# A change to a kernel

A Trainium2 kernel in Tile. Each change is traced through the code before it is run; then its result is given, and at the end why.

## The inputs

From the reference program:

~~~python
D_MODEL = 2048
BATCH = 1
SEQ = 256
DEPTH = 1
CHUNK = 64
Q_BLOCK = 128
N_MEM = 256
EPS = 1e-6
ROPE_THETA = 500000.0
FOX_HEADS = 8
FOX_DIM = 128
FOX_W = FOX_HEADS * FOX_DIM
DIFF_HEADS = 4
DIFF_QK_DIM = 64
DIFF_V_DIM = 2 * DIFF_QK_DIM
DIFF_QK_W = DIFF_HEADS * 2 * DIFF_QK_DIM
DIFF_V_W = DIFF_HEADS * DIFF_V_DIM
ROPE_DIM = DIFF_QK_DIM // 4
MEM_HEADS = 4
MEM_DIM = 128
MEM_W = MEM_HEADS * MEM_DIM
D_FF = 5632
IN_SIZES = (FOX_W, FOX_W, FOX_W, FOX_HEADS, DIFF_QK_W, DIFF_QK_W, DIFF_V_W, MEM_W)
D_IN = sum(IN_SIZES)
kernel_name = 'hybrid_gated_fox_diffattn_macaron_block'
_drawn_inputs = setup_inputs
def setup_inputs(seed: int = 0) -> dict:
    key = jax.random.key(seed)
    ks = iter(jax.random.split(key, 48))
    L = DEPTH
    def nrm(shape, fan_in):
        return jax.random.normal(next(ks), shape, jnp.float32) * fan_in ** -0.5
    def gain(n):
        return 1.0 + 0.05 * jax.random.normal(next(ks), (L, n), jnp.float32)
    return {
        'x': jax.random.normal(next(ks), (BATCH, SEQ, D_MODEL), jnp.float32),
        'mem': jax.random.normal(next(ks), (BATCH, N_MEM, D_MODEL), jnp.float32),
        'ffn1_pre_g': gain(D_MODEL),
        'ffn1_w_gate': nrm((L, D_MODEL, D_FF), D_MODEL),
        'ffn1_w_up': nrm((L, D_MODEL, D_FF), D_MODEL),
        'ffn1_w_down': nrm((L, D_FF, D_MODEL), D_FF),
        'ffn1_post_g': gain(D_MODEL),
        'mix_pre_g': gain(D_MODEL),
        'w_in': nrm((L, D_MODEL, D_IN), D_MODEL),
        'fox_f_bias': jax.random.uniform(next(ks), (L, FOX_HEADS), jnp.float32, 1.0, 4.0),
        'diff_lambda_q1': 0.1 * jax.random.normal(next(ks), (L, DIFF_QK_DIM), jnp.float32),
        'diff_lambda_k1': 0.1 * jax.random.normal(next(ks), (L, DIFF_QK_DIM), jnp.float32),
        'diff_lambda_q2': 0.1 * jax.random.normal(next(ks), (L, DIFF_QK_DIM), jnp.float32),
        'diff_lambda_k2': 0.1 * jax.random.normal(next(ks), (L, DIFF_QK_DIM), jnp.float32),
        'diff_head_g': gain(DIFF_V_DIM),
        'mem_norm_g': gain(D_MODEL),
        'w_mem_kv': nrm((L, D_MODEL, 2 * MEM_W), D_MODEL),
        'w_branch_fox': nrm((L, FOX_W, D_MODEL), FOX_W),
        'w_branch_diff': nrm((L, DIFF_V_W, D_MODEL), DIFF_V_W),
        'w_branch_mem': nrm((L, MEM_W, D_MODEL), MEM_W),
        'w_merge_gate': nrm((L, D_MODEL, 3 * D_MODEL), D_MODEL),
        'b_merge_gate': 0.02 * jax.random.normal(next(ks), (L, 3 * D_MODEL), jnp.float32),
        'w_out': nrm((L, D_MODEL, D_MODEL), D_MODEL),
        'mix_post_g': gain(D_MODEL),
        'ffn2_pre_g': gain(D_MODEL),
        'ffn2_w_gate': nrm((L, D_MODEL, D_FF), D_MODEL),
        'ffn2_w_up': nrm((L, D_MODEL, D_FF), D_MODEL),
        'ffn2_w_down': nrm((L, D_FF, D_MODEL), D_FF),
        'ffn2_post_g': gain(D_MODEL),
    }
def setup_inputs(seed=0):
    import zlib
    import numpy as np
    out = dict(_drawn_inputs(seed))
    spreads = {}
    factors = {'diff_lambda_q1': 200.0,
     'mem_norm_g': 8.0,
     'b_merge_gate': 8.0,
     'ffn2_post_g': 3.466,
     'diff_lambda_q2': 64.0,
     'diff_lambda_k2': 64.0,
     'diff_head_g': 8.0,
     'fox_f_bias': 3.739}
    for name, (base, spread) in spreads.items():
        noise = np.random.default_rng([zlib.crc32(name.encode()), seed]).standard_normal(out[name].shape)
        drawn = base * np.exp(spread * noise) if base else spread * noise
        out[name] = __import__('jax').numpy.asarray(drawn.astype(out[name].dtype))
    for name, factor in factors.items():
        out[name] = (out[name] * factor).astype(out[name].dtype)
    return out
~~~

## The kernel

This version passes the check below. Parts that the changes do not touch are left out, as marked.

~~~python
import math
from contextlib import ExitStack
import concourse.bass as bass
import concourse.tile as tile
from concourse import mybir
from concourse._compat import with_exitstack
F32 = mybir.dt.float32
F32R = mybir.dt.float32r
BF16 = mybir.dt.bfloat16
AF = mybir.ActivationFunctionType
ALU = mybir.AluOpType
AX = mybir.AxisListType
PSUM = bass.MemoryType.PSUM
P = 128
D = 2048
S = 256
KT = D // P
FF = 5632
FT = FF // P
NB = 428
EPS = 1e-6
LAM_INIT = 0.8 - 0.6 * math.exp(-0.3 * 0)
NEG = -1e30
C_G1, C_GM, C_GMEM, C_G2, C_B, C_HG = 0, 16, 32, 48, 64, 112
N_COLS = 113
class Stream:
    def __init__(self, nc, raw_pool, split_pool, n_raw, n_split):
        self.nc = nc
        self.raw_pool, self.split_pool = raw_pool, split_pool
        self.raw_bufs, self.split_bufs = n_raw, n_split
        self.aps, self.plan, self.left = [], [], []
        self.raw, self.split = {}, {}
        self.loaded = self.done = self.pos = self.used = 0
        self.extra_pool = None
    def add(self, name, *aps, extra=()):
        n = len(self.aps)
        self.aps += aps
        self.left += [2] * len(aps)
        for half in range(2):
            for i in range(len(aps)):
                self.plan.append((name, n + i, half, half in extra))
    def new_raw(self):
        t = self.raw_pool.tile([P, D], F32, tag="raw", name="raw")
        self.raw[self.loaded] = t
        self.loaded += 1
        return t, self.aps[self.loaded - 1]
    def load(self):
        first = next((i for i, n in enumerate(self.left) if n), len(self.aps))
        while self.loaded < min(first + self.raw_bufs, len(self.aps)):
            t, ap = self.new_raw()
            self.nc.sync.dma_start(out=t[:, :ap.shape[-1]], in_=ap)
    def ahead(self, most=8):
        for _ in range(most):
            if self.done == len(self.plan):
                break
            _, r, half, extra = self.plan[self.done]
            if extra:
                if self.extra_pool is None:
                    break
                pool, tag = self.extra_pool, "x"
            else:
                if sum(not p[3] for p in self.plan[self.used:self.done]) == self.split_bufs:
                    break
                pool, tag = self.split_pool, ""
            self.load()
            w = self.aps[r].shape[-1] // 2
            src = self.raw[r][:, half * w:(half + 1) * w]
            hi = pool.tile([P, D // 2], F32R, tag="hi" + tag, name="hi")
            lo = pool.tile([P, D // 2], F32R, tag="lo" + tag, name="lo")
            n = 2 if self.done == 0 else 1
            for i in range(n):
                o = slice(i * w // n, (i + 1) * w // n)
                self.nc.scalar.copy(out=hi[:, o], in_=src[:, o])
                self.nc.vector.tensor_tensor(out=lo[:, o], in0=src[:, o], in1=hi[:, o].bitcast(F32), op=ALU.subtract)
            self.split[self.done] = (hi, lo)
            self.left[r] -= 1
            if not self.left[r]:
                del self.raw[r]
            self.done += 1
        self.load()
    def take(self, name, n=1):
        j = self.pos
        assert all(p[0] == name for p in self.plan[j:j + n]), (self.plan[j], name)
        self.ahead()
        self.pos += n
        return [self.split.pop(i) for i in range(j, j + n)]
    def release(self, n=1):
        self.used += n
        assert self.used <= self.pos
@with_exitstack
def tile_block(ctx, tc, x, mem, f1gu, f1d, wqk, wv, wmkv, wgate, wbr, wout, f2gu, f2d,
               cols, rows, lamv, fbias, cf, cb, rope, out):
    nc = tc.nc
    pers = ctx.enter_context(tc.tile_pool(name="pers", bufs=1, side="left"))
    rawp = ctx.enter_context(tc.tile_pool(name="rawp", bufs=3, side="left"))
    splitp = ctx.enter_context(tc.tile_pool(name="splitp", bufs=4, side="left"))
    small = ctx.enter_context(tc.tile_pool(name="small", bufs=4, side="left"))
    mmp = ctx.enter_context(tc.tile_pool(name="mmp", bufs=4, space=PSUM))
    trp = ctx.enter_context(tc.tile_pool(name="trp", bufs=2, space=PSUM))
    sp = ctx.enter_context(tc.tile_pool(name="sp", bufs=2, space=PSUM))
    x_sb = pers.tile([P, 2, D], F32, name="x_sb")
    colt = pers.tile([P, N_COLS], F32, name="colt")
    ident = pers.tile([P, P], F32, name="ident")
    mhalf = pers.tile([P, 1], F32, name="mhalf")
# ... lines 105 to 107 left out
    warm = small.tile([P, 1], F32, name="warm")
    nc.scalar.activation(out=warm, in_=mhalf, func=AF.Silu)
    st = Stream(nc, rawp, splitp, 3, 4)
# ... lines 111 to 136 left out
    class Fillers:
        def __init__(self, gap, most):
            self.gap, self.most, self.now, self.waiting, self.active = gap, most, 0, [], []
        def add(self, steps):
            self.waiting.append(list(steps))
        def __call__(self, drain=False):
            self.now += 1
            for u in self.active:
# ... lines 145 to 150 left out
            if self.waiting and len(self.active) < self.most:
                u = [self.now, self.waiting.pop(0)]
                u[1].pop(0)()
                if u[1]:
                    self.active.append(u)
        def left(self):
            return self.waiting or self.active
    fill = Fillers(3, 2)
    def mm_a(bank, w, kk, act, k, start, stop):
        hi, lo = w
        nc.tensor.matmul(bank, lhsT=hi[:, kk * P:(kk + 1) * P], rhs=act[:, k].rearrange("p s n -> p (s n)"),
                         start=start, stop=False)
        nc.tensor.matmul(bank[:, 0:S], lhsT=lo[:, kk * P:(kk + 1) * P], rhs=act[:, k, 0], start=False, stop=stop)
    def new_bank(name):
        return mmp.tile([P, 512], F32, tag="mm", name=name)
    def proj_a(name, act):
        bank = new_bank("mm_a")
        for half in range(2):
            w, = st.take(name)
            for kk in range(8):
                k = half * 8 + kk
                mm_a(bank, w, kk, act, k, k == 0, k == KT - 1)
            st.release()
            fill()
        return bank
    def proj_a2(name, act, inserts=()):
        banks = [new_bank("mm_a2") for _ in range(2)]
        inserts = dict(inserts)
        for half in range(2):
            ws = st.take(name, 2)
            for kk in range(8):
                k = half * 8 + kk
                inserts.get(k, lambda: None)()
                for i in range(2):
                    mm_a(banks[i], ws[i], kk, act, k, k == 0, k == KT - 1)
            st.release(2)
        return banks
    def mm_b(bank, piece, w, act, t, k0, start, stop):
        hi, lo = piece
        for kk in range(2):
            xh = act[:, k0 + kk, 0, t * P:(t + 1) * P]
            xl = act[:, k0 + kk, 1, t * P:(t + 1) * P]
            wh = hi[:, kk * w:(kk + 1) * w]
            wl = lo[:, kk * w:(kk + 1) * w]
            o = bank[:, 0:w]
            nc.tensor.matmul(o, lhsT=xh, rhs=wh, start=start and kk == 0, stop=False)
            nc.tensor.matmul(o, lhsT=xh, rhs=wl, start=False, stop=False)
            nc.tensor.matmul(o, lhsT=xl, rhs=wh, start=False, stop=stop and kk == 1)
    def proj_b(name, act, nk, w, banks=None, start=True, stop=True, lag=0, first_done=None, inserts=()):
        if banks is None:
            banks = [new_bank("mm_b") for _ in range(2)]
        pieces = nk // 2
        for i in range(pieces - lag):
            p, = st.take(name)
            for t in range(2):
                mm_b(banks[t], p, w, act, t, 2 * i, start and i == 0, stop and i == pieces - 1)
            st.release()
            fill()
        if lag:
            ws = st.take(name, lag)
            inserts = dict(inserts)
            for t in range(2):
                for j in range(lag):
                    i = pieces - lag + j
                    mm_b(banks[t], ws[j], w, act, t, 2 * i, start and i == 0, stop and i == pieces - 1)
                    if t == 1:
                        st.release()
                        inserts.get(j, lambda: None)()
                if t == 0:
                    first_done(banks[0])
        return banks
    def split_to(hi, lo, src, scale=None):
        if scale is None:
            nc.scalar.copy(out=hi, in_=src)
            nc.vector.tensor_tensor(out=lo, in0=src, in1=hi.bitcast(F32), op=ALU.subtract)
        else:
            nc.scalar.activation(out=hi, in_=src, func=AF.Copy, scale=scale)
            nc.vector.scalar_tensor_tensor(out=lo, in0=src, scalar=scale, in1=hi.bitcast(F32),
                                           op0=ALU.mult, op1=ALU.subtract)
    def rstd_of(acc, n, name, factor=1.0):
        f = factor ** -2
        ms = small.tile([P, 1], F32, tag="ms", name="ms_" + name)
        r = small.tile([P, 1], F32, tag="rstd", name="rstd_" + name, bufs=6)
        if acc.shape[-1] > 1:
            ssq = small.tile([P, 1], F32, tag="ssq", name="ssq_" + name)
            nc.vector.reduce_sum(out=ssq, in_=acc, axis=AX.X)
            acc = ssq
        nc.vector.tensor_scalar(out=ms, in0=acc, scalar1=f / n, scalar2=f * EPS, op0=ALU.mult, op1=ALU.add)
        nc.gpsimd.tensor_tensor(out=r, in0=ms, in1=mhalf, op=ALU.pow)
        return r
    def square_sum(acc, src):
        junk = small.tile([P, 512], BF16, tag="junk", name="junk", bufs=1)
        nc.scalar.activation(out=junk, in_=src, func=AF.Square, accum_out=acc)
    def chunk(src, t, c):
        return src[:, t, 512 * c:512 * (c + 1)]
    def token_rstd(src, t):
        acc = small.tile([P, 4], F32, tag="acc", name="acc")
        for c in range(4):
            square_sum(acc[:, c:c + 1], chunk(src, t, c))
        return rstd_of(acc, D, "tok")
    flip = [0]
    def transpose_to(dst, src, t, k0, gcol, pool):
        flip[0] ^= 1
        if flip[0]:
            tr = trp.tile([P, 4, P], F32, tag="tr", name="tr_h")
        else:
            tr = sp.tile([P, 4, P], F32, tag="s", name="tr_h2")
        tg = pool.tile([P, 4, P], F32, tag="tg", name="tg", bufs=2)
        for kk in range(4):
            nc.tensor.transpose(tr[:, kk], src[:, kk * P:(kk + 1) * P], ident)
        for kk in range(4):
            nc.scalar.activation(out=tg[:, kk], in_=tr[:, kk], func=AF.Copy, scale=colt[:, gcol + kk:gcol + kk + 1])
        hi = dst[:, k0:k0 + 4, 0, t * P:(t + 1) * P]
        lo = dst[:, k0:k0 + 4, 1, t * P:(t + 1) * P]
        nc.vector.tensor_copy(out=hi, in_=tg)
        nc.vector.tensor_tensor(out=lo, in0=tg, in1=hi.bitcast(F32), op=ALU.subtract)
    def chunk(src, t, c):
        return src[:, t, 512 * c:512 * (c + 1)]
    def token_rstd(src, t):
        acc = small.tile([P, 4], F32, tag="acc", name="acc")
        for c in range(4):
            square_sum(acc[:, c:c + 1], chunk(src, t, c))
        return rstd_of(acc, D, "tok")
    def row_of(rs, pool):
        tr = trp.tile([P, 512], F32, tag="tr", name="tr_row")
        for t in range(2):
            nc.tensor.matmul(tr[:, t * P:(t + 1) * P], lhsT=rs[t].to_broadcast([P, P]), rhs=ident,
                             start=True, stop=True)
        row = pool.tile([P, S], F32, name="rrow")
        nc.scalar.copy(out=row, in_=tr[:, 0:S])
        return row
    class PostProj:
        def __init__(self, name, act, nk, row, pool, factor):
            self.name, self.act, self.nk, self.row, self.pool, self.factor = name, act, nk, row, pool, factor
            self.fg = pool.tile([P, 2, D], F32, name="fg")
            self.acc = [small.tile([P, 4], F32, tag="acc", name="accp") for _ in range(2)]
            self.r = [None, None]
            self.g = {}
            self.load_g(0)
        def load_g(self, n):
            if n < 4:
                self.g[n] = self.pool.tile([P, 512], F32, tag="g", name="g_row", bufs=1)
                nc.scalar.dma_start(out=self.g[n], in_=rows[self.row:self.row + 1, 512 * n:512 * (n + 1)]
                                    .partition_broadcast(P)[:, 0])
        def evac(self, n, t, bank):
            nc.vector.tensor_tensor(out=chunk(self.fg, t, n), in0=bank, in1=self.g[n], op=ALU.mult)
            square_sum(self.acc[t][:, n:n + 1], bank)
        def body(self):
            for n in range(3):
                banks = proj_b(self.name, self.act, self.nk, 512)
                for t in range(2):
                    self.evac(n, t, banks[t])
                self.load_g(n + 1)
        def last(self, **kw):
            return proj_b(self.name, self.act, self.nk, 512, **kw)
        def scale(self, t, bank):
            self.evac(3, t, bank)
            self.r[t] = rstd_of(self.acc[t], D, "post", self.factor)
        def update(self, t, c):
            xs = chunk(x_sb, t, c)
            nc.vector.scalar_tensor_tensor(out=xs, in0=chunk(self.fg, t, c), scalar=self.r[t], in1=xs,
                                           op0=ALU.mult, op1=ALU.add)
    def lr_sum(dst, bank, tmp_pool, scale=1.0):
        left = tmp_pool.tile([P, S], F32, tag="left", name="left", bufs=2)
        nc.scalar.activation(out=left, in_=bank[:, 0:S], func=AF.Copy, scale=scale)
        if scale == 1.0:
            nc.vector.tensor_tensor(out=dst, in0=bank[:, S:2 * S], in1=left, op=ALU.add)
        else:
            nc.vector.scalar_tensor_tensor(out=dst, in0=bank[:, S:2 * S], scalar=scale, in1=left,
                                           op0=ALU.mult, op1=ALU.add)
    def times_row(dst, row):
        if row is not None:
            nc.vector.tensor_tensor(out=dst, in0=dst, in1=row, op=ALU.mult)
    def ffn_up(idx, hT, setup, inserts=()):
        for m in range(FT):
            bu = None
            if m == 0:
                bg, bu = proj_a2(f"gu{idx}", hT, inserts)
                row, tp, gh = setup()
            else:
                bg = proj_a(f"gate{idx}", hT)
            ga = tp.tile([P, S], F32, tag="ga", name="ga", bufs=1)
            lr_sum(ga, bg, tp)
            times_row(ga, row)
            sg = tp.tile([P, S], F32, tag="sg", name="sg", bufs=1)
            nc.scalar.activation(out=sg, in_=ga, func=AF.Silu)
            times_row(sg, row)
            if bu is None:
                bu = proj_a(f"up{idx}", hT)
            up = tp.tile([P, S], F32, tag="ga", name="up", bufs=1)
            lr_sum(up, bu, tp)
            nc.vector.tensor_tensor(out=up, in0=sg, in1=up, op=ALU.mult)
            split_to(gh[:, m, 0], gh[:, m, 1], up)
        return gh
    ya_stack, yb_stack = ExitStack(), ExitStack()
    h1_stack, g1_stack = ExitStack(), ExitStack()
    hpool = h1_stack.enter_context(tc.tile_pool(name="hT1", bufs=1, side="left", reuse_waits="tile"))
    tp1 = h1_stack.enter_context(tc.tile_pool(name="ft1", bufs=1, side="left", reuse_waits="tile"))
    gp1 = g1_stack.enter_context(tc.tile_pool(name="gh1", bufs=1, side="right", reuse_waits="tile"))
    hT1 = hpool.tile([P, KT, 2, S], F32R, name="hT1")
    gh1 = gp1.tile([P, FT, 2, S], F32R, name="gh1")
    def load_x(c):
        for t in range(2):
            nc.sync.dma_start(out=chunk(x_sb, t, c), in_=x[t * P:(t + 1) * P, 512 * c:512 * (c + 1)])
    (rg, ag), (ru, au) = st.new_raw(), st.new_raw()
    load_x(0)
    nc.sync.dma_start(out=rg[:, 0:1024], in_=ag[:, 0:1024])
# ... lines 358 to 361 left out
    nc.sync.dma_start(out=ru[:, 1024:2048], in_=au[:, 1024:2048])
    def x_in(c):
        for t in range(2):
            transpose_to(hT1, chunk(x_sb, t, c), t, 4 * c, C_G1 + 4 * c, tp1)
    x_in(0)
    st.ahead(2)
    def setup1():
        return row_of([token_rstd(x_sb, t) for t in range(2)], hpool), tp1, gh1
    ffn_up(1, hT1, setup1, {2: lambda: x_in(1), 6: lambda: x_in(2), 10: lambda: x_in(3)})
    h1_stack.close()
    yap = ya_stack.enter_context(tc.tile_pool(name="yap", bufs=1, side="left", reuse_waits="tile"))
    fg_stack = ExitStack()
    fgp = fg_stack.enter_context(tc.tile_pool(name="fg1", bufs=1, side="left", reuse_waits="tile"))
    mha = yap.tile([P, 8, 2, S], F32R, tag="y", name="mha")
    macc = [small.tile([P, 4], F32, name=f"macc{t}", bufs=1) for t in range(2)]
    order = [(c, t) for c in range(4) for t in range(2)]
    mem_c = {}
    def mem_load(i):
        if i < 8:
            c, t = order[i]
            mem_c[i] = fgp.tile([P, 512], F32, tag="mc", name="mem_c", bufs=2)
            nc.scalar.dma_start(out=mem_c[i], in_=mem[t * P:(t + 1) * P, 512 * c:512 * (c + 1)])
    def mem_turn(i, dst):
        c, t = order[i]
        m = mem_c.pop(i)
        transpose_to(dst, m, t, 4 * (c % 2), C_GMEM + 4 * c, fgp)
        square_sum(macc[t][:, c:c + 1], m)
        mem_load(i + 2)
    post1 = PostProj("down1", gh1, FT, 0, fgp, 0.5)
    mem_load(0)
    mem_load(1)
    for i in range(4):
        fill.add([lambda: None] * 2 + [lambda i=i: mem_turn(i, mha)])
    post1.body()
    banks = post1.last()
    for t in range(2):
        post1.scale(t, banks[t])
    g1_stack.close()
    mix = ExitStack()
    h2_stack = ExitStack()
    h2p = h2_stack.enter_context(tc.tile_pool(name="h2p", bufs=1, side="right", reuse_waits="tile"))
    ybp = yb_stack.enter_context(tc.tile_pool(name="ybp", bufs=1, side="right", reuse_waits="tile"))
    h2T = h2p.tile([P, KT, 2, S], F32R, tag="h", name="h2T")
    mhb = ybp.tile([P, 8, 2, S], F32R, tag="y", name="mhb")
    hr, mr = [], []
    def x1_step(c, t):
        post1.update(t, c)
        transpose_to(h2T, chunk(x_sb, t, c), t, 4 * c, C_GM + 4 * c, fgp)
    for i in range(4):
        fill.add([lambda i=i: mem_turn(4 + i, mhb)])
        fill.add([lambda i=i: x1_step(*order[i])])
    for i in range(4, 8):
        fill.add([lambda i=i: x1_step(*order[i])])
    for t in range(2):
        fill.add([lambda t=t: hr.append(token_rstd(x_sb, t))])
    fill.add([lambda: mr.extend(rstd_of(macc[t], D, "mem") for t in range(2))])
    kv = []
    for n in range(2):
        kv.append(proj_b("memkv", mha, 8, 512, stop=False))
    for n in range(2):
        proj_b("memkv", mhb, 8, 512, banks=kv[n], start=False)
    while fill.left():
        fill(drain=True)
    fg_stack.close()
    zp = mix.enter_context(tc.tile_pool(name="zp", bufs=2, side="left", reuse_waits="tile"))
    at_stack = ExitStack()
    ap = at_stack.enter_context(tc.tile_pool(name="ap", bufs=1, side="right", reuse_waits="tile"))
    wk = at_stack.enter_context(tc.tile_pool(name="wk", bufs=2, side="right", reuse_waits="tile"))
    mem_k = ap.tile([P, 4, S], F32, name="mem_k")
    mem_v = ap.tile([P, 2, 512], F32, name="mem_v")
    mk = [wk.tile([P, 512], F32, tag="dqk", name="mk", bufs=4) for _ in range(2)]
    for t in range(2):
        nc.vector.tensor_scalar(out=mem_v[:, t], in0=kv[0][t], scalar1=mr[t], scalar2=None, op0=ALU.mult)
        nc.vector.tensor_scalar(out=mk[t], in0=kv[1][t], scalar1=mr[t], scalar2=None, op0=ALU.mult)
    def memk_transpose(hp):
        tr = trp.tile([P, 2, 2, P], F32, tag="tr", name="tr_mk")
        for hh in range(2):
            for t in range(2):
                o = (2 * hp + hh) * P
                nc.tensor.transpose(tr[:, hh, t], mk[t][:, o:o + P], ident)
        nc.scalar.copy(out=mem_k[:, 2 * hp:2 * hp + 2].rearrange("p h n -> p (h n)"),
                       in_=tr.rearrange("p h t n -> p (h t n)"))
    for hp in range(2):
        fill.add([lambda hp=hp: memk_transpose(hp)])
    vv = ap.tile([P, 2, 1536], F32, name="vv")
    zf = ap.tile([P, 2, 8], F32, name="zf")
    qkd = ap.tile([P, 8, S], F32, name="qkd")
    cbt = ap.tile([P, 3 * P + 16], BF16, name="cbt")
    nc.scalar.dma_start(out=cbt, in_=cb)
    identb = cbt[:, 0:P]
    m_fox = cbt[:, P:2 * P]
    m_diff = cbt[:, 2 * P:3 * P]
    sel = cbt[0:96, 3 * P:3 * P + 8]
    nsel = cbt[0:96, 3 * P + 8:3 * P + 16]
    ropet = ap.tile([P, 2, 2, 8], F32, name="ropet")
    nc.scalar.dma_start(out=ropet, in_=rope)
    lamw = wk.tile([P, 512], F32, tag="pt", name="lamw")
    lamt = lamw[:, 0:256].rearrange("p (a n) -> p a n", a=4)
    nc.scalar.dma_start(out=lamt, in_=lamv.partition_broadcast(P))
    fbt = ap.tile([P, 8], F32, name="fbt")
    nc.scalar.dma_start(out=fbt, in_=fbias.partition_broadcast(P)[:, 0])
    lam = ap.tile([P, 1], F32, name="lam")
    def lambda_of():
        lt = lamw[:, 256:384].rearrange("p (a n) -> p a n", a=2)
        ld = wk.tile([P, 2], F32, tag="ld", name="ld", bufs=1)
        le = wk.tile([P, 2], F32, tag="le", name="le", bufs=1)
        for i in range(2):
            nc.vector.tensor_tensor(out=lt[:, i], in0=lamt[:, 2 * i], in1=lamt[:, 2 * i + 1], op=ALU.mult)
        nc.vector.reduce_sum(out=ld, in_=lt, axis=AX.X)
        nc.scalar.activation(out=le, in_=ld, func=AF.Exp)
        nc.vector.tensor_tensor(out=lam, in0=le[:, 0:1], in1=le[:, 1:2], op=ALU.subtract)
        nc.vector.tensor_scalar(out=lam, in0=lam, scalar1=LAM_INIT, scalar2=None, op0=ALU.add)
    dqk = [wk.tile([P, 512], F32, tag="dqk", name="dqk", bufs=4) for _ in range(4)]
# ... lines 475 to 479 left out
    def rope_apply(i):
        for t in range(2):
# ... lines 482 to 486 left out
            tw = wk.tile([P, 512], F32, tag="pt", name="rp")
# ... lines 488 to 492 left out
    def rope_transpose(i, hp):
        tr = trp.tile([P, 2, 2, P], F32, tag="tr", name="tr_d")
        for hh in range(2):
            for t in range(2):
                o = (2 * hp + hh) * P
                nc.tensor.transpose(tr[:, hh, t], dqk[2 * i + t][:, o:o + P], ident)
        dst = qkd[:, 4 * i + 2 * hp:4 * i + 2 * hp + 2].rearrange("p h n -> p (h n)")
        src = tr.rearrange("p h t n -> p (h t n)")
        if i == 0:
            nc.vector.tensor_scalar(out=dst, in0=src, scalar1=0.125, scalar2=None, op0=ALU.mult)
        else:
            nc.scalar.copy(out=dst, in_=src)
    f3 = ap.tile([96, S], BF16, name="f3")
    def forget_gate():
        d = {}
        def s1():
            utt = wk.tile([P, 512], F32, tag="pt", name="utt")
            nc.scalar.dma_start(out=utt, in_=cf[:, P:P + 2 * S])
            z = wk.tile([P, 2, 8], F32, tag="fz0", name="fz", bufs=1)
            a1 = wk.tile([P, 2, 8], F32, tag="fz1", name="fa", bufs=1)
            u = wk.tile([P, 2, 8], F32, tag="fz2", name="fu", bufs=1)
            w = wk.tile([P, 2, 8], F32, tag="fz3", name="fw", bufs=1)
            lw = wk.tile([P, 2, 8], F32, tag="fz4", name="flw", bufs=1)
            for t in range(2):
                nc.vector.tensor_tensor(out=z[:, t], in0=zf[:, t], in1=fbt, op=ALU.add)
            nc.vector.scalar_tensor_tensor(out=a1, in0=z, scalar=-1.0, in1=z, op0=ALU.mult, op1=ALU.max)
            nc.scalar.activation(out=u, in_=a1, func=AF.Exp, scale=-1.0)
            nc.vector.tensor_scalar(out=w, in0=u, scalar1=1.0, scalar2=None, op0=ALU.add)
            nc.scalar.activation(out=lw, in_=w, func=AF.Ln)
            nc.vector.scalar_tensor_tensor(out=u, in0=w, scalar=-1.0, in1=u, op0=ALU.add, op1=ALU.subtract)
            nc.vector.reciprocal(out=w, in_=w)
            nc.vector.tensor_tensor(out=u, in0=u, in1=w, op=ALU.mult)
            nc.vector.tensor_tensor(out=lw, in0=lw, in1=u, op=ALU.subtract)
            nc.vector.tensor_scalar(out=z, in0=z, scalar1=0.0, scalar2=None, op0=ALU.min)
            lf = wk.tile([P, 2, 96], F32, tag="lf", name="lf", bufs=1)
            nc.vector.memset(lf, 0.0)
            for r in range(3):
                nc.vector.tensor_tensor(out=lf[:, :, 32 * r:32 * r + 8], in0=z, in1=lw, op=ALU.subtract)
            d["ut"], d["lf"] = utt.rearrange("p (a n) -> p a n", a=2), lf
        def s2():
            ps = trp.tile([P, 512], F32, tag="tr", name="fps")
            for t in range(2):
                nc.tensor.matmul(ps[0:96, 0:S], lhsT=d["lf"][:, t], rhs=d["ut"][:, t], start=(t == 0), stop=(t == 1))
            ff = wk.tile([P, S], F32, tag="e", name="ff", bufs=8)[0:96]
            nc.vector.tensor_copy(out=ff, in_=ps[0:96, 0:S])
            pb = wk.tile([96, S], BF16, tag="fb", name="fb", bufs=1)
            for r in range(3):
                nc.vector.tensor_copy(out=pb, in_=ff)
                nc.vector.tensor_copy(out=f3[32 * r:32 * r + 32], in_=pb[32 * r:32 * r + 32])
                if r < 2:
                    nc.vector.tensor_tensor(out=ff, in0=ff, in1=pb, op=ALU.subtract)
        return [s1, s2]
    y_a = yap.tile([P, 8, 2, S], F32R, tag="y", name="y_a")
    y_b = ybp.tile([P, 8, 2, S], F32R, tag="y", name="y_b")
    def softmax_stats(s_ap, n, name):
        nm = small.tile([P, 1], F32, tag="nm", name="nm_" + name)
        nc.vector.tensor_reduce(out=nm, in_=s_ap, axis=AX.X, op=ALU.max, negate=True)
        e = wk.tile([P, S], F32, tag="e", name="e_" + name, bufs=8)
        sm = small.tile([P, 1], F32, tag="sm", name="sm_" + name)
        nc.scalar.activation(out=e[:, 0:n], in_=s_ap, func=AF.Exp, bias=nm, accum_out=sm)
        r = small.tile([P, 1], F32, tag="sr", name="sr_" + name)
        nc.vector.reciprocal(out=r, in_=sm)
        return e, r
    def softmax(s_ap, n, name):
        e, r = softmax_stats(s_ap, n, name)
        nc.vector.tensor_scalar(out=e[:, 0:n], in0=e[:, 0:n], scalar1=r, scalar2=None, op0=ALU.mult)
        return e
    def causal_pt(ps):
        tr = trp.tile([P, 3, P], F32, tag="tr", name="tr_p")
        nc.tensor.transpose(tr[:, 0], ps[0][:, 0:P], ident)
        nc.tensor.transpose(tr[:, 1], ps[1][:, 0:P], ident)
        nc.tensor.transpose(tr[:, 2], ps[1][:, P:S], ident)
        pt = wk.tile([P, 512], F32, tag="pt", name="pt")
        nc.vector.tensor_copy(out=pt[:, 0:3 * P], in_=tr.rearrange("p a n -> p (a n)"))
        return pt
    def fox_unit(h, q, k):
        d = {}
        def s1():
            s = sp.tile([P, 2, S], F32, tag="s", name="s_fox")
            d["e"] = []
            for t in range(2):
                n = (t + 1) * P
                o = s[:, t, 0:n]
                nc.tensor.matmul(o, lhsT=q[:, t * P:(t + 1) * P], rhs=k[:, 0:n], start=True, stop=False)
                nc.tensor.matmul(o, lhsT=f3[:, t * P:(t + 1) * P], rhs=sel[:, h:h + 1].to_broadcast([96, n]),
                                 start=False, stop=False)
                nc.tensor.matmul(o, lhsT=nsel[:, h:h + 1].to_broadcast([96, P]), rhs=f3[:, 0:n],
                                 start=False, stop=False)
                nc.tensor.matmul(s[:, t, n - P:n], lhsT=identb, rhs=m_fox, start=False, stop=True)
                d["e"].append(softmax(o, n, "f"))
        def s2():
            d["pt"] = causal_pt(d["e"])
        def s3():
            o = trp.tile([P, 512], F32, tag="tr", name="o_fox")
            pt = d["pt"]
            nc.tensor.matmul(o[:, 0:S], lhsT=vv[:, 0, h * P:(h + 1) * P], rhs=pt[:, 0:S], start=True, stop=False)
            nc.tensor.matmul(o[:, P:S], lhsT=vv[:, 1, h * P:(h + 1) * P], rhs=pt[:, S:3 * P], start=False, stop=True)
            split_to(y_a[:, h, 0], y_a[:, h, 1], o[:, 0:S])
        return [s1, s2, s3]
    def diff_unit(h):
        d = {"p": []}
        def s1(t):
            n = (t + 1) * P
            s = sp.tile([P, 2, S], F32, tag="s", name="s_diff")
            er = []
            for m in range(2):
                o = s[:, m, 0:n]
                nc.tensor.matmul(o, lhsT=qkd[64 * m:64 * m + 64, h, t * P:(t + 1) * P],
                                 rhs=qkd[64 * m:64 * m + 64, 4 + h, 0:n], start=True, stop=False)
                nc.tensor.matmul(s[:, m, n - P:n], lhsT=identb, rhs=m_diff, start=False, stop=True)
                er.append(softmax_stats(o, n, "d"))
            (e0, r0), (e1, r1) = er
            nc.vector.tensor_scalar(out=e1[:, 0:n], in0=e1[:, 0:n], scalar1=r1, scalar2=lam,
                                    op0=ALU.mult, op1=ALU.mult)
            nc.vector.scalar_tensor_tensor(out=e0[:, 0:n], in0=e0[:, 0:n], scalar=r0, in1=e1[:, 0:n],
                                           op0=ALU.mult, op1=ALU.subtract)
            d["p"].append(e0)
        def s12():
            s1(0)
            s1(1)
        def s2():
            d["pt"] = causal_pt(d["p"])
        def s3():
            o = trp.tile([P, 2, P], F32, tag="tr", name="o_diff")
            pt = d["pt"]
            v0 = vv[:, 0, 1024 + h * P:1024 + (h + 1) * P]
            v1 = vv[:, 1, 1024 + h * P:1024 + (h + 1) * P]
            nc.tensor.matmul(o[:, 0], lhsT=pt[:, 0:P], rhs=v0, start=True, stop=True)
            nc.tensor.matmul(o[:, 1], lhsT=pt[:, P:S], rhs=v0, start=True, stop=False)
            nc.tensor.matmul(o[:, 1], lhsT=pt[:, S:3 * P], rhs=v1, start=False, stop=True)
            yd = wk.tile([P, 2, P], F32, tag="yd", name="yd", bufs=2)
            for t in range(2):
                ssq = small.tile([P, 1], F32, tag="ssq", name="ssq")
                nc.scalar.activation(out=yd[:, t], in_=o[:, t], func=AF.Square, accum_out=ssq)
                r = rstd_of(ssq, P, "d")
                nc.vector.tensor_scalar(out=yd[:, t], in0=o[:, t], scalar1=r, scalar2=1.0 - LAM_INIT,
                                        op0=ALU.mult, op1=ALU.mult)
            d["yd"] = yd
        def s4():
            tr = trp.tile([P, 2, P], F32, tag="tr", name="tr_yd")
            for t in range(2):
                nc.tensor.transpose(tr[:, t], d["yd"][:, t], ident)
            split_to(y_b[:, h, 0], y_b[:, h, 1], tr.rearrange("p t n -> p (t n)"), scale=colt[:, C_HG:C_HG + 1])
        return [s12, s2, s3, s4]
    def mem_unit(h, q):
        d = {}
        def s1():
            s = sp.tile([P, 2, S], F32, tag="s", name="s_mem")
            d["e"] = []
            for t in range(2):
                nc.tensor.matmul(s[:, t], lhsT=q[:, t * P:(t + 1) * P], rhs=mem_k[:, h], start=True, stop=True)
                d["e"].append(softmax(s[:, t], S, "m"))
        def s2():
            tr = trp.tile([P, 2, 2, P], F32, tag="tr", name="tr_pm")
            for kb in range(2):
                for t in range(2):
                    nc.tensor.transpose(tr[:, kb, t], d["e"][t][:, kb * P:(kb + 1) * P], ident)
            pt = wk.tile([P, 512], F32, tag="pt", name="pt_m")
            nc.vector.tensor_copy(out=pt, in_=tr.rearrange("p a t n -> p (a t n)"))
            d["pt"] = pt
        def s3():
            o = trp.tile([P, 512], F32, tag="tr", name="o_mem")
            for kb in range(2):
                nc.tensor.matmul(o[:, 0:S], lhsT=mem_v[:, kb, h * P:(h + 1) * P], rhs=d["pt"][:, kb * S:(kb + 1) * S],
                                 start=(kb == 0), stop=(kb == 1))
            split_to(y_b[:, 4 + h, 0], y_b[:, 4 + h, 1], o[:, 0:S])
        return [s1, s2, s3]
    for n in range(6):
        banks = proj_b("v", h2T, KT, NB)
        if n == 0:
            hrow = row_of(hr, h2p)
        for a, b, dst in segs:
            lo_c, hi_c = max(a, n * NB), min(b, (n + 1) * NB)
            if lo_c < hi_c:
                for t in range(2):
                    o, i = dst(t, lo_c - a, hi_c - a), banks[t][:, lo_c - n * NB:hi_c - n * NB]
                    if t == 0:
                        nc.vector.tensor_scalar(out=o, in0=i, scalar1=hr[t], scalar2=None, op0=ALU.mult)
                    else:
                        nc.scalar.activation(out=o, in_=i, func=AF.Copy, scale=hr[t])
        if n == 0:
            fill.add([lambda_of])
        if n in (1, 2):
            fill.add([lambda i=n - 1: rope_apply(i), lambda i=n - 1: rope_transpose(i, 0),
                      lambda i=n - 1: rope_transpose(i, 1)])
        if n == 3:
# ... lines 679 to 683 left out
    def head(name, scale=1.0):
        v = wk.tile([P, S], F32, tag="q", name=name, bufs=6)
        lr_sum(v, proj_a("qk", h2T), zp, scale=scale)
        times_row(v, hrow)
        return v
# ... lines 689 to 695 left out
    for m in range(KT):
        zs = []
        for b in range(3):
            z = zp.tile([P, S], F32, tag="z", name="z", bufs=4)
# ... lines 700 to 702 left out
        if m == 0:
# ... lines 704 to 706 left out
            mgp = mg_stack.enter_context(tc.tile_pool(name="mgp", bufs=1, side="right", reuse_waits="tile"))
            mT = mgp.tile([P, KT, 2, S], F32R, name="mT")
        bb = [new_bank("mm_br") for _ in range(3)]
        lims = [(0, 8), (8, 12), (12, 16)]
        for half in range(2):
            w, = st.take("br")
            for kk in range(8):
                k = half * 8 + kk
                i = 0 if k < 8 else (1 if k < 12 else 2)
                mm_a(bb[i], w, kk, (y_a, y_b)[half], kk, k == lims[i][0], k == lims[i][1] - 1)
            st.release()
        acc = None
        for b in range(3):
            g = zs[b]
            c = C_B + b * KT + m
            nc.scalar.activation(out=g, in_=g, func=AF.Sigmoid, bias=colt[:, c:c + 1])
            br = zp.tile([P, S], F32, tag="br", name="br")
            lr_sum(br, bb[b], zp)
            nc.vector.tensor_tensor(out=g, in0=br, in1=g, op=ALU.mult)
            if acc is not None:
                nc.vector.tensor_tensor(out=g, in0=acc, in1=g, op=ALU.add)
            acc = g
        split_to(mT[:, m, 0], mT[:, m, 1], acc)
    mix.close()
    ya_stack.close()
    h3T = h2p.tile([P, KT, 2, S], F32R, tag="h", name="h3T")
    fg_stack = ExitStack()
    fgp = fg_stack.enter_context(tc.tile_pool(name="fgm", bufs=1, side="left", reuse_waits="tile"))
    st.extra_pool = fg_stack.enter_context(tc.tile_pool(name="xsplit", bufs=3, side="left", reuse_waits="tile"))
    post2 = PostProj("out", mT, KT, 1, fgp, 1.0)
    def x2_in(t, c):
        transpose_to(h3T, chunk(x_sb, t, c), t, 4 * c, C_G2 + 4 * c, fgp)
    h3r = []
    def first_half(bank):
        post2.scale(0, bank)
        post2.update(0, 0)
        post2.update(0, 1)
    def ins(c):
        if c + 2 < 4:
            post2.update(0, c + 2)
        x2_in(0, c)
    post2.body()
    banks = post2.last(lag=7, first_done=first_half,
                       inserts={1: lambda: ins(0), 2: lambda: ins(1), 3: lambda: ins(2),
                                4: lambda: (ins(3), st.ahead(1)), 5: lambda: (h3r.append(token_rstd(x_sb, 0)), st.ahead(1))})
    post2.scale(1, banks[1])
    post2.update(1, 0)
    x2_in(1, 0)
    post2.update(1, 1)
    x2_in(1, 1)
    def insert_c(c):
        post2.update(1, c)
        x2_in(1, c)
    g2_stack, tp2_stack = ExitStack(), ExitStack()
    def setup2():
        h3r.append(token_rstd(x_sb, 1))
        row = row_of(h3r, h2p)
        fg_stack.close()
        mg_stack.close()
        yb_stack.close()
        tp = tp2_stack.enter_context(tc.tile_pool(name="ft2", bufs=1, side="right", reuse_waits="tile"))
        gp = g2_stack.enter_context(tc.tile_pool(name="gh2", bufs=1, side="left", reuse_waits="tile"))
        return row, tp, gp.tile([P, FT, 2, S], F32R, name="gh2")
    gh2 = ffn_up(2, h3T, setup2, {8: lambda: insert_c(2), 12: lambda: insert_c(3)})
    tp2_stack.close()
    h2_stack.close()
    with tc.tile_pool(name="fg2", bufs=1, side="right", reuse_waits="tile") as fgp:
        post3 = PostProj("down2", gh2, FT, 2, fgp, 0.5)
        def finish(t, bank):
            post3.scale(t, bank)
            for c in range(4):
                post3.update(t, c)
                nc.sync.dma_start(out=out[t * P:(t + 1) * P, 512 * c:512 * (c + 1)], in_=chunk(x_sb, t, c))
        post3.body()
        banks = post3.last(lag=4, first_done=lambda bank: finish(0, bank))
        finish(1, banks[1])
    g2_stack.close()
def _tiles_a(w):
    k, m = w.shape
    return w.reshape(k // P, P, m // P, P).transpose(2, 1, 0, 3).reshape(m // P, P, k)
def _tiles_b(w, n):
    k, m = w.shape
    return w.reshape(k // 512, 4, P, m // n, n).transpose(3, 0, 2, 1, 4).reshape(m // n * (k // 512), P, 4 * n)
def kernel(**inputs):
    import ml_dtypes
# ... lines 792 to 794 left out
    I = {n: np.asarray(a) for n, a in inputs.items()}
    W = {n: (a[0] if n not in ("x", "mem") else a) for n, a in I.items()}
    w_in = W["w_in"]
    fq, fk, fv, ff, dq, dk, dv, mq = np.split(w_in, np.cumsum([1024, 1024, 1024, 8, 512, 512, 512]), axis=1)
    qk = []
    for h in range(8):
# ... lines 801 to 817 left out
    m_diff = np.where(i[None, :] // 64 <= i[:, None] // 64, 0.0, NEG)
# ... lines 819 to 842 left out
    for name, a in arrs.items():
        a = np.ascontiguousarray(a)
        arrays["in_" + name] = a
        args.append(nc.dram_tensor("in_" + name, a.shape, mybir.dt.from_np(a.dtype), kind="ExternalInput").ap())
    args.append(nc.dram_tensor("out_0", (S, D), F32, kind="ExternalOutput").ap())
# ... lines 848 to 853 left out
~~~

## The check

Each version is built for the chip and then run in the instruction-level simulator with its race detector on. The run must end, and the outputs must be finite and agree with the reference within bounds. A version can fail by a data race, a semaphore race, a deadlock, NaN or inf, wrong values, a read of memory that it has not written, or a refusal by the build. The simulator fills memory that was never written with NaN and refuses most reads of bytes that still belong to an earlier tile. Tile gives a tile its slot at its first write; tiles of one tag take their slots in the order in which the code first writes them, while other ready work may be reordered; a deadlock over slots is found when the kernel is built.

## Change 1, to the kernel above

~~~diff
--- before.py
+++ after.py
@@ -292,8 +292,10 @@
                 self.g[n] = self.pool.tile([P, 512], F32, tag="g", name="g_row", bufs=1)
                 nc.scalar.dma_start(out=self.g[n], in_=rows[self.row:self.row + 1, 512 * n:512 * (n + 1)]
                                     .partition_broadcast(P)[:, 0])
+        def gain(self, n, t, bank):
+            nc.vector.tensor_tensor(out=chunk(self.fg, t, n), in0=bank, in1=self.g[n], op=ALU.mult)
         def evac(self, n, t, bank):
-            nc.vector.tensor_tensor(out=chunk(self.fg, t, n), in0=bank, in1=self.g[n], op=ALU.mult)
+            self.gain(n, t, bank)
             square_sum(self.acc[t][:, n:n + 1], bank)
         def body(self):
             for n in range(3):
@@ -304,8 +306,9 @@
         def last(self, **kw):
             return proj_b(self.name, self.act, self.nk, 512, **kw)
         def scale(self, t, bank):
-            self.evac(3, t, bank)
+            square_sum(self.acc[t][:, 3:4], bank)
             self.r[t] = rstd_of(self.acc[t], D, "post", self.factor)
+            self.gain(3, t, bank)
         def update(self, t, c):
             xs = chunk(x_sb, t, c)
             nc.vector.scalar_tensor_tensor(out=xs, in0=chunk(self.fg, t, c), scalar=self.r[t], in1=xs,
@@ -321,14 +324,17 @@
     def times_row(dst, row):
         if row is not None:
             nc.vector.tensor_tensor(out=dst, in0=dst, in1=row, op=ALU.mult)
-    def ffn_up(idx, hT, setup, inserts=()):
+    def ffn_up(idx, hT, stats, setup, inserts=()):
+        first = []
         for m in range(FT):
             bu = None
             if m == 0:
                 bg, bu = proj_a2(f"gu{idx}", hT, inserts)
+                stats()
+                first.append(proj_a(f"gate{idx}", hT))
                 row, tp, gh = setup()
             else:
-                bg = proj_a(f"gate{idx}", hT)
+                bg = first.pop() if first else proj_a(f"gate{idx}", hT)
             ga = tp.tile([P, S], F32, tag="ga", name="ga", bufs=1)
             lr_sum(ga, bg, tp)
             times_row(ga, row)
@@ -365,9 +371,9 @@
             transpose_to(hT1, chunk(x_sb, t, c), t, 4 * c, C_G1 + 4 * c, tp1)
     x_in(0)
     st.ahead(2)
-    def setup1():
-        return row_of([token_rstd(x_sb, t) for t in range(2)], hpool), tp1, gh1
-    ffn_up(1, hT1, setup1, {2: lambda: x_in(1), 6: lambda: x_in(2), 10: lambda: x_in(3)})
+    xr = []
+    ffn_up(1, hT1, lambda: xr.extend(token_rstd(x_sb, t) for t in range(2)), lambda: (row_of(xr, hpool), tp1, gh1),
+           {2: lambda: x_in(1), 6: lambda: x_in(2), 10: lambda: x_in(3)})
     h1_stack.close()
     yap = ya_stack.enter_context(tc.tile_pool(name="yap", bufs=1, side="left", reuse_waits="tile"))
     fg_stack = ExitStack()
@@ -404,14 +410,18 @@
     h2T = h2p.tile([P, KT, 2, S], F32R, tag="h", name="h2T")
     mhb = ybp.tile([P, 8, 2, S], F32R, tag="y", name="mhb")
     hr, mr = [], []
-    def x1_step(c, t):
-        post1.update(t, c)
+    def x1_update(i):
+        if i < 8:
+            post1.update(order[i][1], order[i][0])
+    def x1_step(i):
+        c, t = order[i]
         transpose_to(h2T, chunk(x_sb, t, c), t, 4 * c, C_GM + 4 * c, fgp)
+        x1_update(i + 1)
     for i in range(4):
-        fill.add([lambda i=i: mem_turn(4 + i, mhb)])
-        fill.add([lambda i=i: x1_step(*order[i])])
+        fill.add([lambda i=i: (mem_turn(4 + i, mhb), x1_update(0) if i == 0 else None)])
+        fill.add([lambda i=i: x1_step(i)])
     for i in range(4, 8):
-        fill.add([lambda i=i: x1_step(*order[i])])
+        fill.add([lambda i=i: x1_step(i)])
     for t in range(2):
         fill.add([lambda t=t: hr.append(token_rstd(x_sb, t))])
     fill.add([lambda: mr.extend(rstd_of(macc[t], D, "mem") for t in range(2))])
@@ -570,16 +580,18 @@
         def s1():
             s = sp.tile([P, 2, S], F32, tag="s", name="s_fox")
             d["e"] = []
+            os = []
             for t in range(2):
                 n = (t + 1) * P
                 o = s[:, t, 0:n]
+                os.append(o)
                 nc.tensor.matmul(o, lhsT=q[:, t * P:(t + 1) * P], rhs=k[:, 0:n], start=True, stop=False)
                 nc.tensor.matmul(o, lhsT=f3[:, t * P:(t + 1) * P], rhs=sel[:, h:h + 1].to_broadcast([96, n]),
                                  start=False, stop=False)
                 nc.tensor.matmul(o, lhsT=nsel[:, h:h + 1].to_broadcast([96, P]), rhs=f3[:, 0:n],
                                  start=False, stop=False)
                 nc.tensor.matmul(s[:, t, n - P:n], lhsT=identb, rhs=m_fox, start=False, stop=True)
-                d["e"].append(softmax(o, n, "f"))
+            d["e"] = [softmax(os[t], (t + 1) * P, "f") for t in range(2)]
         def s2():
             d["pt"] = causal_pt(d["e"])
         def s3():
@@ -594,22 +606,18 @@
         def s1(t):
             n = (t + 1) * P
             s = sp.tile([P, 2, S], F32, tag="s", name="s_diff")
-            er = []
             for m in range(2):
                 o = s[:, m, 0:n]
                 nc.tensor.matmul(o, lhsT=qkd[64 * m:64 * m + 64, h, t * P:(t + 1) * P],
                                  rhs=qkd[64 * m:64 * m + 64, 4 + h, 0:n], start=True, stop=False)
                 nc.tensor.matmul(s[:, m, n - P:n], lhsT=identb, rhs=m_diff, start=False, stop=True)
-                er.append(softmax_stats(o, n, "d"))
+            er = [softmax_stats(s[:, m, 0:n], n, "d") for m in range(2)]
             (e0, r0), (e1, r1) = er
             nc.vector.tensor_scalar(out=e1[:, 0:n], in0=e1[:, 0:n], scalar1=r1, scalar2=lam,
                                     op0=ALU.mult, op1=ALU.mult)
             nc.vector.scalar_tensor_tensor(out=e0[:, 0:n], in0=e0[:, 0:n], scalar=r0, in1=e1[:, 0:n],
                                            op0=ALU.mult, op1=ALU.subtract)
             d["p"].append(e0)
-        def s12():
-            s1(0)
-            s1(1)
         def s2():
             d["pt"] = causal_pt(d["p"])
         def s3():
@@ -633,7 +641,7 @@
             for t in range(2):
                 nc.tensor.transpose(tr[:, t], d["yd"][:, t], ident)
             split_to(y_b[:, h, 0], y_b[:, h, 1], tr.rearrange("p t n -> p (t n)"), scale=colt[:, C_HG:C_HG + 1])
-        return [s12, s2, s3, s4]
+        return [lambda: s1(0), lambda: s1(1), s2, s3, s4]
     def mem_unit(h, q):
         d = {}
         def s1():
@@ -641,7 +649,7 @@
             d["e"] = []
             for t in range(2):
                 nc.tensor.matmul(s[:, t], lhsT=q[:, t * P:(t + 1) * P], rhs=mem_k[:, h], start=True, stop=True)
-                d["e"].append(softmax(s[:, t], S, "m"))
+            d["e"] = [softmax(s[:, t], S, "m") for t in range(2)]
         def s2():
             tr = trp.tile([P, 2, 2, P], F32, tag="tr", name="tr_pm")
             for kb in range(2):
@@ -739,27 +747,19 @@
     h3r = []
     def first_half(bank):
         post2.scale(0, bank)
-        post2.update(0, 0)
-        post2.update(0, 1)
-    def ins(c):
-        if c + 2 < 4:
-            post2.update(0, c + 2)
-        x2_in(0, c)
+        for c in range(4):
+            post2.update(0, c)
     post2.body()
     banks = post2.last(lag=7, first_done=first_half,
-                       inserts={1: lambda: ins(0), 2: lambda: ins(1), 3: lambda: ins(2),
-                                4: lambda: (ins(3), st.ahead(1)), 5: lambda: (h3r.append(token_rstd(x_sb, 0)), st.ahead(1))})
+                       inserts={1: lambda: x2_in(0, 0), 2: lambda: x2_in(0, 1), 3: lambda: x2_in(0, 2),
+                                4: lambda: (x2_in(0, 3), st.ahead(1))})
     post2.scale(1, banks[1])
     post2.update(1, 0)
+    st.ahead(1)
     x2_in(1, 0)
     post2.update(1, 1)
-    x2_in(1, 1)
-    def insert_c(c):
-        post2.update(1, c)
-        x2_in(1, c)
     g2_stack, tp2_stack = ExitStack(), ExitStack()
     def setup2():
-        h3r.append(token_rstd(x_sb, 1))
         row = row_of(h3r, h2p)
         fg_stack.close()
         mg_stack.close()
@@ -767,7 +767,9 @@
         tp = tp2_stack.enter_context(tc.tile_pool(name="ft2", bufs=1, side="right", reuse_waits="tile"))
         gp = g2_stack.enter_context(tc.tile_pool(name="gh2", bufs=1, side="left", reuse_waits="tile"))
         return row, tp, gp.tile([P, FT, 2, S], F32R, name="gh2")
-    gh2 = ffn_up(2, h3T, setup2, {8: lambda: insert_c(2), 12: lambda: insert_c(3)})
+    gh2 = ffn_up(2, h3T, lambda: h3r.extend(token_rstd(x_sb, t) for t in range(2)), setup2,
+                 {2: lambda: (x2_in(1, 1), post2.update(1, 2)), 5: lambda: (x2_in(1, 2), post2.update(1, 3)),
+                  7: lambda: x2_in(1, 3)})
     tp2_stack.close()
     h2_stack.close()
     with tc.tile_pool(name="fg2", bufs=1, side="right", reuse_waits="tile") as fgp:
~~~

### Trace

1. The hunks, in order.
- `PostProj.gain` is split out of `evac`; it reads `bank` and `g[n]` and writes `fg`.
- `scale`: order becomes square, `rstd_of`, `gain(3)`; tag "mm" bank, `acc[t][:, 3:4]`.
- `ffn_up`: `stats()` and the gate projection of m=1 move before `setup()`; tags "mm" (4), "rstd" (6), "acc" (4), split tiles.
- FFN1 call: `xr` list.
- `x1_update`/`x1_step`: the update runs one step ahead; `x_sb`, `h2T`.
- `fox_unit`, `diff_unit`, `mem_unit`: softmax after both groups in one `sp` tile; `s12` becomes two steps; tags "e" (8), "nm", "sm", "sr" (4 each).
- Phase `post2`: updates and `x2_in` move; `st.ahead(1)` moves.
- `setup2` loses `token_rstd`; new inserts at k=2, 5, 7.

2. `scale`. Both readers of `bank` remain, one on ScalarE and one on VectorE; Tile serializes same-bank pairs of two engines within a tile. `g[3]` was loaded by `load_g(n + 1)` at n=2. `update` reads `fg` chunk 3 only after `scale` returns, so `gain(3)` has written it.

3. Stream order in `ffn_up`. Before: gu, then gate, up for m=1, and so on. After: gu, gate (early), m=0 epilogue with no take, m=1 pops `first` and takes up, m=2 takes gate, up. The names are taken in the same sequence, so the assert in `take` holds. At m=43 `first` is empty and gate, up are taken as usual.

4. Slots of "mm" in FFN1. `bg`, `bu` and the early gate make three of four. Up of m=1 is the fourth; gate of m=2 reuses `bg`, whose reader `lr_sum(ga, bg, tp)` precedes it in the code. `row_of` uses `trp`, not `mmp`. `xr` is filled by `stats()` before `setup()` reads it.

5. Slots of "mm" in FFN2. The two `post2` banks are read last in `scale(0)` and `scale(1)`, both before `proj_a2`. `bg`, `bu` take the other two slots, the early gate takes a `post2` slot, up of m=1 the other. No writer needs a slot whose reader comes later.

6. Does the early gate read a complete `hT`? In FFN1 the inserts at k=2, 6, 10 precede the readers k=4, 8, 12. In FFN2 `x2_in(0, 0..3)` run at j=1..4 of the lag loop (lag 7, j runs 0..6). `x2_in(1, 0)` precedes k=0; `x2_in(1, 1)` at k=2 precedes k=4; `x2_in(1, 2)` at k=5 precedes k=8; `x2_in(1, 3)` at k=7 precedes k=12. All eight chunks are written before their first read.

7. Is each chunk updated once and before its transpose? t=0: all four in `first_half`, which `first_done` calls before the t=1 loop with its inserts. t=1: `update(1, 0)` before `x2_in(1, 0)`; `update(1, 1)` before k=2; `update(1, 2)` at k=2 before k=5; `update(1, 3)` at k=5 before k=7. `stats` runs after `proj_a2`, so both `token_rstd` calls see the updated `x_sb`. `h3r` holds t=0 then t=1.

8. `fill()` inside the early `proj_a` now runs before `setup`. In FFN1 nothing has been added yet. The mixer's last drain lies in left-out lines. `fg_stack.close()` in `setup2` still comes after the last use of `fgp` (k=7).

9. Does the early gate use tiles of `xsplit`, which `setup2` closes? The `extra=` plan is in lines 111 to 136, left out. With `bufs=3` and lag 7 against four split slots, the printed code cannot fix which pieces are extra. The change moves the close later, after the gate's matmuls, so pieces taken from that pool are read earlier relative to the close than before.

10. `take` calls `ahead()` then pops pieces. At the early gate `used == pos`, since `proj_a2` ends in `release(2)`, so `ahead` can split up to four unreleased pieces and the pop finds its piece. The moved `st.ahead(1)` only changes when a prefetch is traced; the count test `== self.split_bufs` bounds it. At that point all seven lagged pieces are released.

11. `x1` fillers. Each unit has one step; in `__call__` the printed lines pop `waiting` in FIFO order, run step 0 at once, and keep the unit only `if u[1]`. Order: mem_turn(4) with update(0), x1_step(0) with update(1), mem_turn(5), x1_step(1) with update(2), up to x1_step(7), where `i < 8` blocks update(8). Updates 0..7 each run once, each before its transpose, and all before `token_rstd`. Leftover three-step units of `mha` were added earlier and unchanged. The middle of `__call__` is left out.

12. Written-bits in `fox_unit.s1`. `s` is [P, 2, 256] fp32, 2 KiB, one bank. Group t=0 ends with `stop=True`, then t=1 starts with `start=True`. The Trainium skill, "PSUM — Partial Sum Buffer", states that a first matmul clears the bits of the whole bank on the quadrants it writes but leaves the data, which VectorE and ScalarE can still read. Its warning concerns a group that accumulates again after the clear; t=0 has no matmul after t=1 starts. The later softmax of `os[0]` reads columns 0..127, which still hold the scores.

13. `diff_unit.s1`. m=0 writes columns 0..n from rows 0:64, then the full-row `identb` matmul; m=1 uses rows 64:128 into columns 256..256+n of the same bank. The removed `softmax_stats` between them took a wait with it: Tile had made m=1's matmul follow the VectorE and ScalarE reads of the bank, which followed m=0's matmuls. Now the TensorE writes have queue order only.

14. Is that enough? The same PSUM page states that writes from different row tiles of one tiling mode into one bank and quadrant collide. The sequence is A (rows 0:64, K=64), B (K=128, `identb`), C (rows 64:128), D (K=128). Adjacent pairs A-B, B-C, C-D each involve a full-array matmul. A and C are different row tiles of one mode, both writing all 128 partitions of one bank, with no semaphore between them any longer.

15. The Trainium skill, "TensorE: Matmul & The Clock Gate", states that matmuls start and end in program order and that different row groups overlap. B occupies all rows and shares rows with both A and C, so it is no tile running beside either; C starts after B starts. Whether a full-array matmul in between counts as separating A from C the skill does not say. Tile warns that two row tiles writing one bank are outside its protection and that each should get its own PSUM tile; here they share `s`, and the only explicit order is gone.

16. Slots for the softmaxes. Two calls use two each of "nm", "sm", "sr" with readers in the same step. Splitting `s12` leaves a unit holding at most three "e" tiles live, and at most two between its steps; three active units stay within eight. `d["p"]` is filled t=0 then t=1. In `mem_unit` both matmuls use all 128 rows with `start=True, stop=True`.

17. Weighing. Data flow, stream order and slots close at the lines quoted. The open item is step 15: two row-tile writes into one PSUM bank whose cross-engine ordering was removed, separated only by the `identb` matmul in queue order. If B counts as ordering, the version passes. The documented exception fits A and C directly, so the forecast is a PSUM bank conflict reported as a race in the first `diff_unit.s1`.

Verdict before the run: it fails with a data race (chance of passing: 45 in 100).

### Result

The version failed with a data race.

~~~text
PsumBankConflict: PSUM bank conflict (core 0): PE WRITE(s_diff_7567) and the earlier PE WRITE(s_diff_7567) both use PSUM bank 6, partitions 0-31, and nothing orders them: the earlier instruction is PE instruction #4597 and engine PE is only synchronized with PE instructions through #4544. PSUM collision: two Tensor Engine matmuls from different row tiles (stationary operands at SBUF partitions 0 and 64, tiling mode 64x128) write the same PSUM bank quadrant (partitions 0-127 and 0-127) without ordering. The PE array runs different row tiles of one tiling mode concurrently; on trn2 this is NRT error 1004 (PSUM_COLLISION) at 4 or more fp32 columns per matmul and silently wrong sums at 1-2 columns.
Prior Instruction I-7568 :  PE Matmult out=[dt.float32@s_diff_7567_set:[[512, 128], [1, 128]]] in=[dt.float32@qkd_6846_set+1024:[[2048, 64], [1, 128]], dt.float32@qkd_6846_set:[[2048, 64], [1, 128]]] start_tensor_calc=True stop_tensor_calc=False tile_size=(64, 128) tile_position=(0, 0) 
Current Instruction I-7570 :  PE Matmult out=[dt.float32@s_diff_7567_set+256:[[512, 128], [1, 128]]] in=[dt.float32@qkd_6846_set+132096:[[2048, 64], [1, 128]], dt.float32@qkd_6846_set+131072:[[2048, 64], [1, 128]]] start_tensor_calc=True stop_tensor_calc=False tile_size=(64, 128) tile_position=(64, 0) 
~~~

## Trying a fix

Steps 13 to 15 found this: I-7568 (m=0, partition 0) and I-7570 (m=1, partition 64) write bank 6 through one `s_diff`, with PE synchronized only through #4544. Giving each `m` its own PSUM tile cures it and keeps both softmaxes after the matmuls.

~~~diff
--- before.py
+++ after.py
@@ -606,11 +606,11 @@
         def s1(t):
             n = (t + 1) * P
-            s = sp.tile([P, 2, S], F32, tag="s", name="s_diff")
+            sm = [sp.tile([P, S], F32, tag="s", name="s_diff") for _ in range(2)]
             for m in range(2):
-                o = s[:, m, 0:n]
+                o = sm[m][:, 0:n]
                 nc.tensor.matmul(o, lhsT=qkd[64 * m:64 * m + 64, h, t * P:(t + 1) * P],
                                  rhs=qkd[64 * m:64 * m + 64, 4 + h, 0:n], start=True, stop=False)
-                nc.tensor.matmul(s[:, m, n - P:n], lhsT=identb, rhs=m_diff, start=False, stop=True)
-            er = [softmax_stats(s[:, m, 0:n], n, "d") for m in range(2)]
+                nc.tensor.matmul(sm[m][:, n - P:n], lhsT=identb, rhs=m_diff, start=False, stop=True)
+            er = [softmax_stats(sm[m][:, 0:n], n, "d") for m in range(2)]
             (e0, r0), (e1, r1) = er
             nc.vector.tensor_scalar(out=e1[:, 0:n], in0=e1[:, 0:n], scalar1=r1, scalar2=lam,
~~~

The two live tiles fill both `sp` slots, so the row tiles write different banks. A later `s` tile waits for the softmax reads of the bank it reuses, which also orders it after the earlier matmuls. PSUM stays at 4 + 2 + 2 = 8 banks. Both tiles are read in the step that writes them, so no slot cycle appears. A second fault in the moved fillers or prefetches could still show, but a pass is more likely. Chance of passing: 84 in 100.

The patched version passed the check.

The pass confirms that separate `s_diff` tiles remove the reported conflict; the patched version was not run on a chip. The patch cures the fault, since the two row tiles now write different banks. It keeps both softmaxes after the matmuls. It gives up a spare `sp` slot: during each `s1` no other tile of tag "s" fits, neither another unit's scores nor `tr_h2`. No other printed matmul starts its operands at partition 64.

## Why change 1 failed

The deciding rule is in the message and in the Trainium skill, "PSUM — Partial Sum Buffer": different row tiles of one tiling mode must not write one bank and quadrant unsynchronized. The message grants nothing for the `identb` matmul between them. In the passing kernel `er.append(softmax_stats(o, n, "d"))` sat inside the m loop and protected these lines. The skill measures error 1004 for such writes at 4 or more fp32 columns.

The trace in hindsight. The forecast was right. Steps 13 and 14 decided it and hold: they named the wait lost with `softmax_stats` and the pair A and C. The result settles step 15's doubt for the checker: the `identb` matmul in between does not count as ordering. The trace should have weighted that more heavily. Steps 8, 9 and 11 rested partly on left-out lines, as did step 16's count of "e" slots, which depends on unit scheduling. The trace named no second fault, and the patched version passed without showing one.

To carry over. When a VectorE or ScalarE read is moved out from between matmuls into one PSUM tile, check whether those matmuls take operands from different start partitions in one tiling mode. If so, the moved read may have been their only ordering, and a full-array matmul in between does not satisfy the checker.
